# A change to a kernel

A Trainium2 kernel in raw Bass. Each change is traced through the code before it is run; then its result is given, and at the end why.

## The inputs

From the reference program:

~~~python
D_MODEL = 1024
BATCH = 1
SEQ = 512
DEPTH = 2
GRID_W = 64
NA_HEADS = 8
NA_HEAD_DIM = 64
NA_WIN_ROWS = 8
NA_WIN_COLS = 16
NA_W = NA_HEADS * NA_HEAD_DIM
RET_HEADS = 4
RET_QK_DIM = 128
RET_V_DIM = 256
RET_CHUNK = 128
RET_QK_W = RET_HEADS * RET_QK_DIM
RET_V_W = RET_HEADS * RET_V_DIM
ROPE_BASE = 10000.0
IN_SIZES = (NA_W, NA_W, NA_W, RET_QK_W, RET_QK_W, RET_V_W, RET_V_W, D_MODEL, D_MODEL)
IN_SPLITS = tuple(int(s) for s in np.cumsum(IN_SIZES)[:-1])
D_IN = int(sum(IN_SIZES))
D_FF = 2816
CONV_W = 3
PLE_DIM = 256
LN_EPS = 1e-5
GN_EPS = 1e-6
DEEPNORM_ALPHA = (2.0 * DEPTH) ** 0.25
DEEPNORM_BETA = (8.0 * DEPTH) ** -0.25
DEPTH_2 = 1
D_MIX = D_MODEL
D_POOL = D_MIX // 2
D_SSM = D_MIX - D_POOL
POOL_WINDOWS = (2, 4, 8, 16)
N_POOL_GROUPS = len(POOL_WINDOWS)
POOL_GROUP = D_POOL // N_POOL_GROUPS
SSM_GROUP = 16
N_SSM_GROUPS = D_SSM // SSM_GROUP
SSM_STATE = 64
D_FF_2 = -(-8 * D_MODEL // (3 * 256)) * 256
RMS_EPS = 1e-6
DT_MIN = 1e-3
DT_MAX = 1e-1
def setup_inputs(seed=0):
    out = dict(first_inputs(seed))
    for name, value in second_inputs(seed + 1).items():
        if name != "x":
            out[name + "_2"] = value
    return out
def setup_inputs(seed=0):
    import zlib
    import numpy as np
    out = dict(_drawn_inputs(seed))
    spreads = {}
    factors = {'na_rpb': 48.0,
     'ret_decay_b': 21.408,
     'w_branch_a': 5.518,
     'conv_b': 8.0,
     'norm_mix_2': 6.115,
     'pool_scale_2': 6.814,
     'lam_re_2': 64.0,
     'lam_im_2': 42.6,
     'log_dt_2': 43.52,
     'b_re_2': 60.344,
     'b_im_2': 60.392,
     'c_re_2': 59.288,
     'c_im_2': 59.08,
     'b_glu_2': 200.0,
     'norm_ffn_2': 16.581,
     'norm_final_2': 22.443,
     'ret_decay_f': 23.848,
     'ln1_b': 8.0,
     'ln2_b': 8.0}
    for name, (base, spread) in spreads.items():
        noise = np.random.default_rng([zlib.crc32(name.encode()), seed]).standard_normal(out[name].shape)
        drawn = base * np.exp(spread * noise) if base else spread * noise
        out[name] = __import__('jax').numpy.asarray(drawn.astype(out[name].dtype))
    for name, factor in factors.items():
        out[name] = (out[name] * factor).astype(out[name].dtype)
    return out
~~~

## The kernel

This version passes the check below. Parts that the changes do not touch are left out, as marked.

~~~python
import concourse.bass as bass
from concourse import mybir
from contextlib import ExitStack
F32 = mybir.dt.float32
F32R = mybir.dt.float32r
ALU = mybir.AluOpType
ACT = mybir.ActivationFunctionType
P = 128
T = 512
D = 1024
KT = D // P
DEPTH = 2
GRID_W, ROWS, WIN_ROWS, WIN_COLS = 64, 8, 8, 16
NA_HEADS, NA_DH = 8, 64
CB = GRID_W // 16
RET_H, RET_DK, RET_DV = 4, 128, 256
FF = 2816
FT = FF // P
PLE_T = 2
ALPHA = (2.0 * DEPTH) ** 0.25
LN_EPS, GN_EPS, RMS_EPS = 1e-5, 1e-6, 1e-6
RING = 4
UT = 8
ATT_U, BR_U, OUT_U, PLE_U, UP_U, DOWN_U = 4 * 12, 2 * 8, 8, 10, 2 * FT, FT
ATT0 = 0
BR0 = ATT0 + ATT_U
OUT0 = BR0 + BR_U
PLE0 = OUT0 + OUT_U
UP0 = PLE0 + PLE_U
DOWN0 = UP0 + UP_U
# ... lines 31 to 33 left out
OUT_R0 = BR_R0 + 20
PLE_R0 = OUT_R0 + 8
UP_R0 = PLE_R0 + 12
DOWN_R0 = UP_R0 + 44
# ... lines 38 to 42 left out
MIX = DEPTH
MIN_U0, MP_U0, GLU_U0, MP2_U0, MS_U0, GU_U0 = 0, 8, 10, 12, 14, 18
MDOWN_U0 = GU_U0 + UP_U
MIX_U = MDOWN_U0 + DOWN_U
MIN_R0, WP_R0, MP_R0, GLU_R0, MP2_R0, MS_R0, GU_R0 = 0, 8, 12, 16, 20, 24, 32
# ... lines 48 to 53 left out
SG, SCH, SN = 32, 16, 64
# ... lines 55 to 58 left out
NORM_C, POOLS_C, SKIP_C, BGLU_C, HALF_C, QUART_C, INV_C = 0, 24, 28, 32, 36, 38, 42
MPAR = INV_C + SP_T * 16
# ... lines 61 to 65 left out
QUARTER_LO = QUARTER - QUARTER_HI - QUARTER_MID
LN2 = 0.6931471805599453
LN2_HI = 0.693359375
# ... lines 69 to 74 stand in the diff
def build(nc, a, out):
    ctx = ExitStack()
    with ctx:
        at = [nc.sbuf_base]
        def place(name, shape, dt=F32, offset=None):
            size = 4
            for s in shape[1:]:
                size *= s
            if offset is None:
                offset, at[0] = at[0], at[0] + (size + 31) // 32 * 32
            return nc.alloc_sbuf_tensor_at(name, shape, dt, offset=offset)
        def sem(name):
            return ctx.enter_context(nc.semaphore(name))
# ... lines 88 to 91 left out
        xh = place("xh", [P, KT, T], F32R)
        xl = place("xl", [P, KT, T], F32R)
# ... lines 94 to 96 left out
        mean_w = place("mean_w", [P, P])
        pick = place("pick", [P, 4, P])
        ln_eps = place("ln_eps", [P, 1])
        warm = place("warm", [P, 1])
        gn_eps = place("gn_eps", [P, 1])
        lnp = place("lnp", [P, DEPTH, 4, KT])
# ... lines 103 to 120 left out
        tmp_at = at[0]
# ... lines 122 to 130 left out
        bias = place("bias", [P, 2, 3 * P], offset=z_at + 12288)
# ... lines 132 to 144 left out
        d_tmp = place("d_tmp", [P, 7 * P], offset=tmp_at + 23552)
        d_tab = place("d_tab", [P, 7 * P])
        d_next = place("d_next", [P, 7 * P], offset=z_at - 4096)
# ... lines 148 to 153 stand in the diff
        g_lo = place("g_lo", [P, FT, T], F32R, offset=a_at + FT * T * 4)
        at[0] = max(at[0], a_at + 2 * FT * T * 4)
        z_sum_at = at[0]
        z_sum = place("z_sum", [P, T])
# ... lines 158 to 163 left out
        mpar = place("mpar", [P, MPAR])
# ... lines 165 to 185 left out
        rstd_2 = place("rstd_2", [P, T], offset=a_at + 4096)
# ... lines 187 to 189 left out
        rstd_1 = place("rstd_1", [P, P], offset=a_at + 24576)
# ... lines 191 to 193 left out
        xm_hi = place("xm_hi", [P, KT, T], F32R, offset=a_at + 32768)
        xm_lo = place("xm_lo", [P, KT, T], F32R, offset=a_at + 49152)
# ... lines 196 to 205 left out
        rstd_3 = place("rstd_3", [P, T], offset=xh_at + KT * T * 4)
# ... lines 207 to 215 left out
        assert at[0] <= nc.sbuf_usable_end, (at[0], nc.sbuf_usable_end)
        psum = ctx.enter_context(nc.psum_tensor("psum", [P, 8, T], F32))
        bank = [psum[:, i, :] for i in range(8)]
# ... lines 219 to 224 stand in the diff
        unit_used = sem("unit_used")
        mid_done = sem("mid_unit_result_done")
        bank_free = [sem(f"unit_bank_free{i}") for i in range(2)]
# ... lines 228 to 230 left out
        x_hi, x_lo = sem("x_hi"), sem("x_lo")
# ... lines 232 to 238 left out
        dterm_copy, dtab_moved = sem("decay_rates_copied"), sem("decay_table_moved")
        dterm, dtab_ready = sem("decay_terms"), sem("decay_table_ready")
# ... lines 241 to 246 left out
        rope_in, rope_sin, rope_cos, rope_ready = (sem(f"rope_{n}") for n in ("in", "sin", "cos", "ready"))
        o_done, gn_stat, gn_aggr = sem("ret_out_done"), sem("gn_stats"), sem("gn_aggr")
        std_ready, ginv_ready, o_norm = sem("gn_std"), sem("gn_inv"), sem("ret_out_normed")
        ot_done, ot_read = sem("ret_out_turned"), sem("yb_ready")
# ... lines 251 to 259 stand in the diff
        p_in, p_hi_s, p_lo_s = sem("p_in"), sem("p_hi_done"), sem("p_lo_done")
        ple_term, zpre = sem("ple_term"), sem("z_pre_ready")
        conv_mid, conv_left = sem("conv_centre"), sem("conv_left")
        gelu_done, glu_done = sem("gelu_done"), sem("glu_done")
        g_hi_s, g_lo_s = sem("g_hi_done"), sem("g_lo_done")
# ... lines 265 to 293 left out
        def free_before(L, r, i=0):
            return L * (LAYER_R // 2) + i + r // 2 + 1
        def after_result(L, r, i=0):
            return bank_free[r % 2], free_before(L, r, i) + 1
# ... lines 298 to 352 left out
        def _(pool):
            def low_part(n, s):
                pool.wait_ge(hi_done, n * RING + (s + 1))
                pool.tensor_tensor(w_lo[s][:, :, :], stage[s][:, :, :], w_hi[s][:, :, :].bitcast(F32),
                                   ALU.subtract).then_inc(lo_done, 1)
# ... lines 358 to 528 left out
            low_parts(30, 32)
            def add_tile(total, tiles, k, summed, before, ready):
                pool.wait_ge(*ready)
# ... lines 532 to 549 stand in the diff
                        low_part(n, s)
                pool.wait_ge(mean_done, 2 * L + 1)
                k = 1
# ... lines 553 to 562 stand in the diff
            def b_powers():
                pool.wait_ge(wb_in, 16)
                ar, ai = abar[:, 0, :, :], abar[:, 1, :, :]
# ... lines 566 to 636 left out
        def _(pe):
            def passes(dst, lhs, rhs, start, stop, swapped=False):
                for n, (i, j) in enumerate(((0, 0), (0, 1), (1, 0))):
                    mm = pe.matmul(dst, lhs[i], rhs[j], start=start and n == 0, stop=stop and n == 2)
                return mm
            def take_unit(L, u, i=0):
                pe.wait_ge(lo_done, L * LAYER_U + i + u + 1)
            def take_bank(L, r, i=0):
                pe.wait_ge(bank_free[r % 2], free_before(L, r, i))
                return U_BANK[r % 2]
# ... lines 647 to 656 stand in the diff
                return xh[:, k, :], xl[:, k, :]
            def first_units(L, u, r, x_done, ui=0, ri=0, parts=x_parts, inside=lambda k: None):
                lag = 2
                for k in range(KT + lag):
                    inside(k)
                    for i in range(2):
                        c = k - lag * i
                        if not 0 <= c < KT:
                            continue
                        if c == 0:
                            take_unit(L, u + i, ui)
                            take_bank(L, r + i, ri)
                        if i == 0:
                            pe.wait_ge(x_lo, x_done + (c + 1))
                        mm = passes(U_BANK[(r + i) % 2][:, :], wt(u + i, c), parts(c), c == 0, c == KT - 1)
                        if c == KT - 1:
                            mm.then_inc(unit_used, 1)
# ... lines 674 to 787 left out
            def branches(L, i):
                ui, ri = i * 8, i * 5
# ... lines 790 to 793 left out
                for m in range(4):
# ... lines 795 to 798 left out
                    for k in range(4):
                        mm = passes(dst[:, :], wt(u, 4 * (m % 2) + k), (ya_hi[:, k, :], ya_lo[:, k, :]), k == 0, k == 3)
                    mm.then_inc(unit_used if m % 2 else mid_done, 1)
# ... lines 802 to 812 stand in the diff
                return mm
            def mean_square(n, total, last):
# ... lines 815 to 817 left out
                pe.wait_ge(squared, n * KT + KT)
                square_sum(last, False, True).then_inc(square_mean, 1)
            def spread(n, rs):
                pe.wait_ge(lrstd, n + 1)
                for i in range(4):
                    mm = pe.matmul(S_BANK[0][:, i * P:(i + 1) * P], pick[:, i, :], rs[:, 0:P], start=True, stop=True)
# ... lines 824 to 830 stand in the diff
            def out_proj(L):
# ... lines 832 to 849 stand in the diff
                    feature_unit(L, PLE0 + 1 + m, PLE_R0 + m, x_parts)
                take_unit(L, PLE0 + 9)
                for m in range(4):
                    dst = take_bank(L, PLE_R0 + KT + m)
# ... lines 854 to 864 stand in the diff
                            pe.wait_ge(*split(k))
                        mm = passes(dst[:, :], wt(u0 + i // UT, i % UT), (g_hi[:, k, :], g_lo[:, k, :]), k == 0, k == FT - 1)
                        if i % UT == UT - 1:
                            mm.then_inc(unit_used, 1)
                        elif k == FT - 1:
                            mm.then_inc(mid_done, 1)
            def conv_kernel(q):
                for c in range(2):
                    for m in range(4):
                        r0 = m * 2 * SCH
                        mm = pe.matmul(T_BANK[0][r0:r0 + 2 * SCH, q * 2 * SCH * BT:(q + 1) * 2 * SCH * BT], b_st[:, c, 4 * q + m, :],
# ... lines 876 to 890 stand in the diff
                def xm_parts(k):
                    return xm_hi[:, k, :], xm_lo[:, k, :]
                def in_unit(m, dst):
                    take_unit(MIX, MIN_U0 + m)
                    for k in range(KT):
                        mm = passes(dst[:, :], wt(MIN_U0 + m, k), xm_parts(k), k == 0, k == KT - 1)
                    mm.then_inc(unit_used, 1)
                def block_inputs(q):
# ... lines 899 to 901 left out
                    for j in range(BT):
                        for c in range(2):
                            for k in range(4):
                                r0 = k * 2 * SCH
# ... lines 906 to 935 left out
                def half_units(u0, r0, count, ready, parts):
                    for m in range(2 * count):
# ... lines 938 to 941 left out
                        for k in range(SP_T):
                            pe.wait_ge(*ready(k))
                            mm = passes(dst[:, :], wt(u, 4 * (m % 2) + k), parts(k), k == 0, k == SP_T - 1)
                        mm.then_inc(unit_used if m % 2 else mid_done, 1)
# ... lines 946 to 953 stand in the diff
                spread(n0, rstd_1)
                in_unit(3, O_BANK)
# ... lines 956 to 1010 left out
        def _(act):
            def round_ahead(L, u, i=0):
                n = u + 3
                s = n % RING
                act.wait_ge(landed[s], (L * (LAYER_U // RING) + n // RING + 1) * 16 + i * (16 // RING))
                act.wait_ge(unit_used, L * LAYER_U + i + (u + 1))
                act.activation(w_hi[s][:, :, :], stage[s][:, :, :], ACT.Copy).then_inc(hi_done, 1)
# ... lines 1018 to 1105 left out
            def branches(L, i):
# ... lines 1107 to 1115 left out
                for m in range(4):
                    round_ahead(L, BR0 + 4 + m, ui)
                    act.wait_ge(merged, it * 4 + (m + 1))
                    act.activation(merged_p[:, bass.ds(i * 4 + m, 1), :].rearrange("p s n -> p (s n)"),
                                   m_tmp[m % 2][:, :], ACT.Copy).then_inc(merged_hi, 1)
            def split_branch_inputs(L):
                act.wait_ge(ya_ready, L * 4 + 4)
                act.wait_ge(ot_read, L * 8 + 10)
                act.activation(ya_hi[:, :, :], ya[:, :, :], ACT.Copy).then_inc(br_hi, 1)
                for h in range(2):
# ... lines 1126 to 1149 stand in the diff
                for k in range(KT):
                    b = lnp[:, bass.ds(L, 1), 2 * which + 1, k]
                    act.wait_ge(normed, n * KT + (k + 1))
                    if not to_mixer:
                        act.activation(xh[:, k, :], p_sig[k % 4][:, :], ACT.Identity, bias=b).then_inc(x_hi, 1)
                    act.activation(z[:, k, :], p_sig[k % 4][:, :], ACT.Identity, bias=b).then_inc(x_ready, 1)
                    if to_mixer and k:
                        mixer_high(k - 1)
                if to_mixer:
# ... lines 1159 to 1165 stand in the diff
                    if m >= 4:
                        act.wait_ge(zpre, L * 8 + (m - 3))
                    act.activation(p_sig[m % 4][:, :], U_BANK[m % 2][:, :], ACT.Sigmoid).then_inc(bank_free[m % 2], 1)
                round_ahead(L, PLE0 + 9)
            def up(L, j):
                it = L * FT + j * 2
                for c in range(2):
                    for half, buf in ((0, conv_a), (1, conv_b)):
# ... lines 1174 to 1177 left out
                        act.activation(buf[c][:, :], U_BANK[half][:, :], ACT.Identity,
                                       scale=convp[:, bass.ds(L, 1), 1, ch].rearrange("p l c -> p (l c)"),
                                       bias=convp[:, bass.ds(L, 1), 3, ch].rearrange("p l c -> p (l c)")).then_inc(conv_mid, 1)
# ... lines 1181 to 1185 left out
            def root(n, dst, ready):
                act.wait_ge(*ready)
                act.wait_ge(rms_set, 1)
                act.activation(dst[:, 0:P], S_BANK[1][:, 0:P], ACT.Sqrt, bias=rms_eps[:, :]).then_inc(lstd, 1)
# ... lines 1190 to 1194 left out
            def mixer():
# ... lines 1196 to 1210 left out
                def pool_out(g):
                    scale = mpar[:, POOLS_C + g:POOLS_C + g + 1]
# ... lines 1213 to 1215 left out
                def gelu_high(q):
# ... lines 1217 to 1222 left out
                    act.activation(yg_hi[:, q, :], y, ACT.Copy).then_inc(yg_hi_s, 1)
                for k in range(KT):
                    square(n0, k, sq_1, (x_ready, (n0 - 1) * KT + (k + 1)))
# ... lines 1226 to 1232 stand in the diff
                act.wait_ge(kernel_done, SP_T)
                for h in range(4):
                    act.activation(k_conv[:, :, :, h * 2 * SCH:(h + 1) * 2 * SCH].rearrange("p q k n -> p (q k) n"),
                                   T_BANK[0][:, 0:SP_T * BT * 2 * SCH].rearrange("p (a n) -> p a n", n=2 * SCH), ACT.Copy,
                                   scale=mpar[:, QUART_C + h:QUART_C + h + 1]).then_inc(kernel_ready, 1)
# ... lines 1238 to 1251 left out
                for m in range(SP_T):
# ... lines 1253 to 1259 left out
                    act.activation(glu_sig[m % 2][:, :], U_BANK[m % 2][:, :], ACT.Sigmoid,
                                   bias=mpar[:, BGLU_C + m:BGLU_C + m + 1]).then_inc(bank_free[m % 2], 1)
                ahead(MP2_U0)
                for m in range(SP_T):
                    act.wait_ge(y_ssm, m + 1)
                    act.activation(mix_hi[:, SP_T + m, :], u_all[:, SP_T + m, :], ACT.Copy).then_inc(mix_hi_s, 1)
                ahead(MP2_U0 + 1)
                sqrt_table()
                for m in range(KT):
                    if m % 2 == 0:
                        ahead(MS_U0 + m // 2)
# ... lines 1271 to 1277 stand in the diff
                        round_ahead(MIX, u, j * 4)
                        act.wait_ge(bank_free[0], free_before(MIX, GU_R0 + 2 * c, j * 2) + 1)
# ... lines 1280 to 1286 left out
                for u in range(DOWN_U):
                    ahead(MDOWN_U0 + u)
                    while sq_m < KT and ((sq_m + 1) * FT - 1) // UT < u:
                        square(n0 + 2, sq_m, sq_3, after(MDOWN_R0 + sq_m))
# ... lines 1291 to 1297 stand in the diff
            act.wait_ge(consts_set, 2)
            act.activation(warm[:, :], ln_eps[:, :], ACT.Copy)
            def first_high(n):
                act.wait_ge(landed[n], 16)
                act.activation(w_hi[n][:, :, :], stage[n][:, :, :], ACT.Copy).then_inc(hi_done, 1)
# ... lines 1303 to 1317 left out
            for L in range(DEPTH):
# ... lines 1319 to 1324 left out
                act.dma_start(p_raw[:, :, :], a["p"][bass.ds(L, 1)].rearrange("s p k n -> p (s k) n")).then_inc(p_in, 16)
# ... lines 1326 to 1328 left out
                for k in range(KT):
                    round_ahead(L, OUT0 + k)
# ... lines 1331 to 1336 stand in the diff
                    up(L, j)
                sqrt_table()
                if L == DEPTH - 1:
                    act.dma_start(c_st[:], a["c_st"]).then_inc(c_in, 16)
                else:
                    act.wait_ge(g_lo_s, (L + 1) * FT)
# ... lines 1343 to 1345 left out
                for k in range(DOWN_U):
                    round_ahead(L, DOWN0 + k)
                    if L == DEPTH - 1 and k == DOWN_U - 4:
# ... lines 1349 to 1354 stand in the diff
        def _(dve):
            def unit_result(L, u, i=0):
                dve.wait_ge(unit_used, L * LAYER_U + i + (u + 2))
            def decay_table(it, d_tab, d_tmp):
                dve.tensor_copy(lg_now, decay[:, :, bass.ds(it, 1)].rearrange("p d s -> p (d s)")).then_inc(dterm_copy, 1)
# ... lines 1360 to 1364 left out
            def attention(L, t, last=False):
                it = L * 4 + t
                ui, ri = t * 12, t * 6
# ... lines 1368 to 1497 left out
            def branches(L, i):
# ... lines 1499 to 1509 left out
                for m in range(4):
# ... lines 1511 to 1516 left out
                    dve.tensor_tensor(merged_p[:, bass.ds(i * 4 + (8 + m), 1), :].rearrange("p s n -> p (s n)"), m_tmp[m % 2][:, :],
                                      merged_p[:, bass.ds(i * 4 + m, 1), :].rearrange("p s n -> p (s n)").bitcast(F32),
                                      ALU.subtract).then_inc(merged_lo, 1)
# ... lines 1520 to 1534 stand in the diff
                        dve.tensor_tensor(p_lo[:, :, :], p_raw[:, :, :], p_hi[:, :, :].bitcast(F32), ALU.subtract).then_inc(p_lo_s, 1)
# ... lines 1536 to 1566 stand in the diff
                    sig = p_sig[m % 4]
                    gate = PLE_R0 + m
                    dve.wait_ge(bank_free[gate % 2], free_before(L, gate) + 1)
# ... lines 1570 to 1582 left out
            def up(L, j):
                it = L * FT + j * 2
                for c in range(2):
# ... lines 1586 to 1597 left out
                    dve.wait_ge(bank_free[1], free_before(L, UP_R0 + 2 * c + 1, j * 2) + 1)
                    dve.tensor_tensor(conv_b[c][:, :], conv_a[c][:, :], conv_b[c][:, :], ALU.mult).then_inc(glu_done, 1)
                    dve.wait_ge(g_hi_s, it + (c + 1))
                    g = bass.ds(j * 2 + c, 1)
                    dve.tensor_tensor(g_lo[:, g, :].rearrange("p s n -> p (s n)"), conv_b[c][:, :],
# ... lines 1603 to 1608 stand in the diff
                        unit_result(L, DOWN0 + last // UT)
# ... lines 1610 to 1616 stand in the diff
                    if L == DEPTH - 1 and m == 0:
                        c_first()
                    if L == DEPTH - 1 and m in (1, 2):
# ... lines 1620 to 1944 left out
    rows, cols = np.arange(ROWS), np.arange(16)
# ... lines 1946 to 1948 left out
    spread = table[:, :, dr[:, None, None, :, None], dc[None, :, :, None, :] + 16]
# ... lines 1950 to 1961 left out
        first = np.clip(q - WIN_COLS // 2, 0, GRID_W - WIN_COLS)
# ... lines 1963 to 2006 left out
~~~

## The check

Each version is built for the chip and then run in the instruction-level simulator with its race detector on. The run must end, and the outputs must be finite and agree with the reference within bounds. A version can fail by a data race, a semaphore race, a deadlock, NaN or inf, wrong values, a read of memory that it has not written, or a refusal by the build. The simulator fills memory that was never written with NaN and refuses most reads of bytes that still belong to an earlier tile. The race detector takes semaphore waits and drains, with what follows from them, as order. Queue order serves between TensorE's matmuls and transposes, except in the row-tile case below; on another engine it does not order a compute instruction's write after an earlier compute instruction's read, whatever the distance. It also counts as data races, when nothing orders them, two engines on one PSUM bank and 32-partition quadrant, reads included; two matmuls from different row tiles of one tiling mode into one bank and quadrant; and two Pool instructions in which different Q7 cores both read or both write the same 16 partitions, the cores being counted from each operand's start partition. A wait on an engine's compute instruction covers its earlier compute instructions. Most reads of SBUF or PSUM bytes last written under another tensor's name are refused, padding included.

## Change 1, to the kernel above

~~~diff
--- before.py
+++ after.py
@@ -69,6 +69,9 @@
 LN2_LO = LN2 - LN2_HI
 ROUND = 1.5 * 2.0 ** 23
 EXP_MAX, EXP_MIN = 88.0, -87.0
+OUT_ORDER, OUT_EARLY = (0, 1, 6, 7, 2, 3, 4, 5), 6
+DOWN_ORDER, DOWN_EARLY = (0, 1, 7, 2, 3, 4, 5, 6), 7
+LN_ADDS = OUT_EARLY - 1 + DOWN_EARLY - 1
 EXP_C = [1 / 5040, 1 / 720, 1 / 120, 1 / 24, 1 / 6, 1 / 2, 1.0]
 SIN_C = [1 / 362880, -1 / 5040, 1 / 120, -1 / 6]
 COS_C = [-1 / 3628800, 1 / 40320, -1 / 720, 1 / 24, -1 / 2]
@@ -148,6 +151,7 @@
         d_next_tmp = place("d_next_tmp", [P, 7 * P], offset=z_at - 8192)
         m_tmp = [place(f"m_tmp{i}", [P, T], offset=z_at + 2048 * i) for i in range(2)]
         sq = [place(f"sq{i}", [P, T], offset=a_at + 8192 + 2048 * i) for i in range(4)]
+        sq_out = [place(f"sq_out{i}", [P, T], offset=tmp_at + 2048 * i) for i in range(KT)]
         rstd = place("rstd", [P, T], offset=a_at + 16384)
         p_sig = [place(f"p_sig{i}", [P, T], offset=a_at + 18432 + 2048 * i) for i in range(4)]
         g_hi = place("g_hi", [P, FT, T], F32R, offset=a_at)
@@ -219,6 +223,9 @@
         U_BANK, S_BANK, T_BANK, Y_BANK, O_BANK = bank[0:2], bank[2:4], bank[4:6], bank[6], bank[7]
         V_BANKS = psum[:, 2:6, :]
         PLE_BANK = (*T_BANK, Y_BANK, O_BANK)
+        SQ_BANK = (T_BANK[1], Y_BANK)
+        C_BANK, R_BANK, SHIFT_BANK = S_BANK[0], S_BANK[0], S_BANK[1]
+        LN_SQ, LN_SHIFT = U_BANK[0][:, 0:P], S_BANK[1][:, 0:P]
         landed = [sem(f"unit_landed{i}") for i in range(RING)]
         hi_done = sem("unit_hi_done")
         lo_done = sem("unit_lo_done")
@@ -251,9 +258,12 @@
         sig_ready = sem("silu_sigmoid")
         br_hi, br_lo = sem("branch_in_hi"), sem("branch_in_lo")
         merged, merged_hi, merged_lo = sem("merged"), sem("merged_hi"), sem("merged_lo")
-        z_joined, mean_done, centred = sem("z_joined"), sem("mean_done"), sem("centred")
+        z_joined, mean_done, centred = sem("z_joined"), sem("early_mean_done"), sem("centred")
+        sq_added, moments_done, shift_done = sem("early_square_added"), sem("ln_square_mean_done"), sem("late_mean_done")
+        shift_sq, shift_kept, var_ready = sem("late_mean_squared"), sem("late_mean_kept"), sem("ln_variance")
+        shift_spread, shifted = sem("late_mean_spread"), sem("ln_shifted")
         z_summed, sq_summed, square_mean = sem("z_summed"), sem("squares_summed"), sem("square_mean_done")
-        squared, sq_used = sem("squared"), sem("square_used")
+        squared = sem("squared")
         rstd_spread = sem("rstd_spread")
         lstd, lrstd, normed = sem("ln_std"), sem("ln_rstd"), sem("ln_normed")
         x_ready = sem("x_ready")
@@ -532,18 +542,30 @@
                 if k > 1:
                     pool.wait_ge(summed, before + (k - 1))
                 pool.tensor_tensor(total[:, :], tiles(0) if k == 1 else total[:, :], tiles(k), ALU.add).then_inc(summed, 1)
+            def x_low(n, k):
+                pool.wait_ge(x_hi, n * KT + (KT + k + 1))
+                pool.wait_ge(x_ready, n * KT + (k + 1))
+                tt(xl[:, k, :], z[:, k, :], xh[:, k, :].bitcast(F32), ALU.subtract).then_inc(x_lo, 1)
             z_tile = lambda k: z[:, k, :]
             for L in range(DEPTH):
                 base = L * LAYER_U // RING
-                with pool.Fori(base + (0 if L else 8), base + OUT0 // RING + 1) as n:
+                if L:
+                    for s in range(RING - 1):
+                        low_part(base, s)
+                    for k in range(KT):
+                        x_low(2 * L - 1, k)
+                    low_part(base, RING - 1)
+                with pool.Fori(base + (1 if L else 8), base + OUT0 // RING + 1) as n:
                     for s in range(RING):
                         low_part(n, s)
                 if L:
-                    pool.wait_ge(mean_done, 2 * L)
+                    pool.wait_ge(moments_done, 2 * L)
                 for k in range(KT):
+                    if 1 <= k < OUT_EARLY:
+                        add_tile(z_sum, z_tile, k, z_summed, L * LN_ADDS, after_result(L, OUT_R0 + k))
                     low_part(base + OUT0 // RING + 1 + k // RING, k % RING)
-                    if 1 <= k < KT - 1:
-                        add_tile(z_sum, z_tile, k, z_summed, 2 * L * (KT - 2), after_result(L, OUT_R0 + k))
+                for k in range(KT):
+                    x_low(2 * L, k)
                 down_round = DOWN0 // RING + 1
                 with pool.Fori(base + OUT0 // RING + 3, base + down_round) as n:
                     for s in range(RING):
@@ -553,10 +575,10 @@
                 for u in range(down_round * RING, LAYER_U):
                     low_part(base + u // RING, u % RING)
                     if k < KT - 1 and (u == LAYER_U - 1 or DOWN0 + ((k + 1) * FT - 1) // UT + RING <= u):
-                        add_tile(z_sum, z_tile, k, z_summed, (2 * L + 1) * (KT - 2), after_result(L, DOWN_R0 + k))
+                        add_tile(z_sum, z_tile, k, z_summed, L * LN_ADDS + OUT_EARLY - 1, after_result(L, DOWN_R0 + k))
                         k += 1
                 for k in range(k, KT - 1):
-                    add_tile(z_sum, z_tile, k, z_summed, (2 * L + 1) * (KT - 2), after_result(L, DOWN_R0 + k))
+                    add_tile(z_sum, z_tile, k, z_summed, L * LN_ADDS + OUT_EARLY - 1, after_result(L, DOWN_R0 + k))
             mixer_round = DEPTH * LAYER_U // RING
             def mixer_low(u):
                 low_part(mixer_round + u // RING, u % RING)
@@ -647,10 +669,11 @@
             def wt(u, k):
                 s = u % RING
                 return w_hi[s][:, k, :], w_lo[s][:, k, :]
-            def feature_unit(L, u, r, rhs, ui=0, ri=0):
+            def feature_unit(L, u, r, rhs, ui=0, ri=0, inside=lambda k: None):
                 take_unit(L, u, ui)
                 dst = take_bank(L, r, ri)
                 for k in range(KT):
+                    inside(k)
                     mm = passes(dst[:, :], wt(u, k), rhs(k), k == 0, k == KT - 1)
                 mm.then_inc(unit_used, 1)
             def x_parts(k):
@@ -802,11 +825,22 @@
                 pe.wait_ge(br_lo, L * 3 + 3)
                 for m in range(4):
                     feature_unit(L, BR0 + 4 + m, BR_R0 + 6 + m, lambda k: (yb_hi[:, k, :], yb_lo[:, k, :]), ui, ri)
-            def mean(n, ready):
-                pe.wait_ge(z_summed, n * (KT - 2) + (KT - 2))
-                pe.matmul(S_BANK[0][:, :], mean_w[:, :], z_sum[:, :], start=True, stop=False)
+            def early_mean(n, adds):
+                pe.wait_ge(z_summed, adds)
+                pe.matmul(C_BANK[:, :], mean_w[:, :], z_sum[:, :], start=True, stop=True).then_inc(mean_done, 1)
+            def ln_moment(dst, tile, first=False, last=False):
+                for i in range(4):
+                    mm = pe.matmul(dst[32 * i:32 * i + 32, :], mean_w[:, 0:32], tile[:, i * P:(i + 1) * P], start=first, stop=last)
+                return mm
+            def ln_spread(dst, rows, ready, done):
                 pe.wait_ge(*ready)
-                pe.matmul(S_BANK[0][:, :], mean_w[:, :], z[:, KT - 1, :], start=False, stop=True).then_inc(mean_done, 1)
+                for i in range(4):
+                    mm = pe.matmul(dst[:, i * P:(i + 1) * P], pick[:, i, :], rows, start=True, stop=True)
+                mm.then_inc(done, 1)
+            def spread_shift(n):
+                ln_spread(SHIFT_BANK, rstd[:, P:2 * P], (shift_kept, n + 1), shift_spread)
+            def spread_scale(n):
+                ln_spread(R_BANK, rstd[:, 0:P], (lrstd, n + 1), rstd_spread)
             def square_sum(tile, first, last):
                 for i in range(4):
                     mm = pe.matmul(S_BANK[1][32 * i:32 * i + 32, 0:P], mean_w[:, 0:32], tile[:, i * P:(i + 1) * P], start=first, stop=last)
@@ -824,7 +858,9 @@
                 mm.then_inc(rstd_spread, 1)
             def square_term(n, k, squares):
                 pe.wait_ge(squared, n * KT + (k + 1))
-                square_sum(squares[k % len(squares)], k == 0, k == KT - 1).then_inc(sq_used, 1)
+                mm = square_sum(squares[k % len(squares)], k == 0, k == KT - 1)
+                if k == KT - 1:
+                    mm.then_inc(square_mean, 1)
             def variance(n, squares):
                 for k in range(KT):
                     square_term(n, k, squares)
@@ -832,18 +868,40 @@
                 def merged_parts(k):
                     pe.wait_ge(merged_lo, L * 8 + (k + 1))
                     return merged_p[:, k, :], merged_p[:, 8 + k, :]
+                n = 2 * L
+                squares = [k for k in OUT_ORDER if k < KT - 1]
+                def mean_inside(k):
+                    if k == 5:
+                        early_mean(n, L * LN_ADDS + OUT_EARLY - 1)
+                def squares_inside(k):
+                    if k == 6:
+                        pe.wait_ge(bank_free[0], free_before(L, PLE_R0))
+                        for c in range(4):
+                            pe.wait_ge(squared, n * KT + (c + 1))
+                            ln_moment(LN_SQ, sq_out[squares[c]], first=c == 0)
                 for m in range(KT):
-                    feature_unit(L, OUT0 + m, OUT_R0 + m, merged_parts)
-                mean(L * 2, after_result(L, OUT_R0 + KT - 1))
-                variance(L * 2, sq)
-                pe.wait_ge(p_lo_s, L + 1)
-                take_unit(L, PLE0)
-                for m in range(4):
-                    if m == 2:
-                        spread(L * 2, rstd)
+                    feature_unit(L, OUT0 + m, OUT_R0 + m, merged_parts,
+                                 inside=mean_inside if m == KT - 2 else squares_inside if m == KT - 1 else lambda k: None)
+                def product(m):
                     for k in range(PLE_T):
                         mm = passes(PLE_BANK[m][:, :], wt(PLE0, PLE_T * m + k), (p_hi[:, k, :], p_lo[:, k, :]), k == 0, k == PLE_T - 1)
                     mm.then_inc(unit_used if m == 3 else mid_done, 1)
+                for c in range(4, KT - 1):
+                    pe.wait_ge(squared, n * KT + (c + 1))
+                    ln_moment(LN_SQ, sq_out[squares[c]])
+                pe.wait_ge(centred, n * KT + (OUT_ORDER.index(6) + 1))
+                ln_moment(LN_SHIFT, z[:, 6, :], first=True)
+                pe.wait_ge(*after_result(L, OUT_R0 + KT - 1))
+                ln_moment(LN_SHIFT, z[:, 7, :], last=True).then_inc(shift_done, 1)
+                pe.wait_ge(squared, n * KT + KT)
+                ln_moment(LN_SQ, sq_out[7], last=True).then_inc(moments_done, 1)
+                pe.wait_ge(p_lo_s, L + 1)
+                take_unit(L, PLE0)
+                product(0)
+                spread_shift(n)
+                spread_scale(n)
+                for m in range(1, 4):
+                    product(m)
             def ple(L):
                 first_units(L, PLE0 + 1, PLE_R0, (L * 2 + 1) * KT)
                 for m in range(2, KT):
@@ -854,11 +912,12 @@
                     for k in range(PLE_T):
                         mm = passes(dst[:, :], wt(PLE0 + 9, PLE_T * m + k), (p_hi[:, k, :], p_lo[:, k, :]), k == 0, k == PLE_T - 1)
                     mm.then_inc(unit_used if m == 3 else mid_done, 1)
-            def down(L, u0, r0, split):
+            def down(L, u0, r0, split, inside=lambda i: None):
                 for m in range(KT):
                     dst = take_bank(L, r0 + m)
                     for k in range(FT):
                         i = m * FT + k
+                        inside(i)
                         if i % UT == 0:
                             take_unit(L, u0 + i // UT)
                         if m == 0:
@@ -876,15 +935,26 @@
                                        c_pow[:, 4 * q + m, c, 0:BT, :].rearrange("p k n -> p (k n)"), start=c == 0, stop=c == 1)
                 mm.then_inc(kernel_done, 1)
             def down_layer(L):
-                down(L, DOWN0, DOWN_R0, lambda k: (g_lo_s, L * FT + (k + 1)))
-                mean(L * 2 + 1, after_result(L, DOWN_R0 + KT - 1))
+                n = 2 * L + 1
+                def mean_inside(i):
+                    if i == (KT - 1) * FT + 4:
+                        early_mean(n, (L + 1) * LN_ADDS)
+                down(L, DOWN0, DOWN_R0, lambda k: (g_lo_s, L * FT + (k + 1)), mean_inside)
                 if L == DEPTH - 1:
                     pe.wait_ge(c_ready, 2 * BT + 2)
                     pe.wait_ge(b_in, 16)
                     conv_kernel(0)
+                pe.wait_ge(bank_free[0], free_before(L + 1, 0))
+                pe.wait_ge(sq_added, (L + 1) * (DOWN_EARLY - 1))
+                ln_moment(LN_SQ, z_sum, first=True)
+                pe.wait_ge(*after_result(L, DOWN_R0 + KT - 1))
+                ln_moment(LN_SHIFT, z[:, 7, :], first=True, last=True).then_inc(shift_done, 1)
+                pe.wait_ge(squared, n * KT + KT)
+                ln_moment(LN_SQ, sq[0], last=True).then_inc(moments_done, 1)
+                if L == DEPTH - 1:
                     conv_kernel(1)
-                variance(L * 2 + 1, sq)
-                spread(L * 2 + 1, rstd)
+                spread_shift(n)
+                spread_scale(n)
             def mixer():
                 n0 = MIX * 2
                 by_place = lambda x: x.rearrange("p (b j) -> p b j", j=BT)
@@ -946,8 +1016,15 @@
                 pool_mix = ((lambda k: (mix_lo_s, k + 1)), (lambda k: (mix_hi[:, k, :], mix_lo[:, k, :])))
                 ssm_mix = ((lambda k: (mix_lo_s, SP_T + k + 1)), (lambda k: (mix_hi[:, SP_T + k, :], mix_lo[:, SP_T + k, :])))
                 ssm_y = ((lambda k: (yg_lo_s, k + 1)), (lambda k: (yg_hi[:, k, :], yg_lo[:, k, :])))
-                first_units(MIX, MIN_U0, MIN_R0, n0 * KT, parts=xm_parts)
-                in_unit(2, Y_BANK)
+                for u in range(3):
+                    take_unit(MIX, MIN_U0 + u)
+                dst = [take_bank(MIX, MIN_R0), take_bank(MIX, MIN_R0 + 1), Y_BANK]
+                for k in range(KT):
+                    pe.wait_ge(x_lo, n0 * KT + (k + 1))
+                    for u in range(3):
+                        mm = passes(dst[u][:, :], wt(MIN_U0 + u, k), xm_parts(k), k == 0, k == KT - 1)
+                        if k == KT - 1:
+                            mm.then_inc(unit_used, 1)
                 variance(n0, sq_1)
                 conv_kernel(2)
                 conv_kernel(3)
@@ -1126,24 +1203,37 @@
                     act.activation(yb_hi[:, 4 * h:4 * h + 4, :], yb[:, 4 * h:4 * h + 4, :], ACT.Copy).then_inc(br_hi, 1)
             def sqrt_table():
                 act.activation(warm[:, :], ln_eps[:, :], ACT.Sqrt)
+            def square_out(L, c):
+                n, k = 2 * L, OUT_ORDER[c]
+                act.wait_ge(centred, n * KT + (c + 1))
+                act.activation(sq_out[k][:, :], z[:, k, :], ACT.Square).then_inc(squared, 1)
+            def square_down(L, c):
+                n, k = 2 * L + 1, DOWN_ORDER[c]
+                act.wait_ge(centred, n * KT + (c + 1))
+                if k == 0:
+                    act.activation(z_sum[:, :], z[:, k, :], ACT.Square).then_inc(squared, 1)
+                else:
+                    if k > 2:
+                        act.wait_ge(sq_added, L * (DOWN_EARLY - 1) + (k - 2))
+                    act.activation(SQ_BANK[k % 2][:, :], z[:, k, :], ACT.Square).then_inc(squared, 1)
             def norm(L, which):
                 n = L * 2 + which
                 to_mixer = n == DEPTH * 2 - 1
-                if which and not to_mixer:
-                    act.wait_ge(dterm, (L * 4 + 4) * 3 + 3)
-                    act.wait_ge(mean_done, n + 1)
-                    act.activation(d_tab[:, :], d_next[:, :], ACT.Copy).then_inc(dtab_moved, 1)
-                for k in range(KT):
-                    act.wait_ge(centred, n * KT + (k + 1))
-                    if k >= 4:
-                        act.wait_ge(sq_used, n * KT + (k - 3))
-                    act.activation(sq[k % 4][:, :], z[:, k, :], ACT.Square).then_inc(squared, 1)
+                act.wait_ge(*after_result(L, (DOWN_R0 if which else OUT_R0) + KT - 1))
+                act.activation((sq[0] if which else sq_out[7])[:, :], z[:, 7, :], ACT.Square).then_inc(squared, 1)
+                act.wait_ge(shift_kept, n + 1)
+                act.activation(rstd[:, 2 * P:3 * P], rstd[:, P:2 * P], ACT.Square).then_inc(shift_sq, 1)
+                act.wait_ge(var_ready, n + 1)
+                act.activation(rstd[:, 0:P], rstd[:, 3 * P:4 * P], ACT.Sqrt, bias=ln_eps[:, :]).then_inc(lstd, 1)
                 if to_mixer:
+                    round_ahead(MIX, MIN_U0)
                     act.dma_start(w_b[:, BT - 1, :, :, :], a["w_b"]).then_inc(wb_in, 16)
                     act.dma_start(w_pool[:], a["w_pool"]).then_inc(wp_in, 16)
-                    round_ahead(MIX, MIN_U0)
-                act.wait_ge(sq_used, n * KT + KT)
-                act.activation(rstd[:, 0:P], S_BANK[1][:, 0:P], ACT.Sqrt, bias=ln_eps[:, :]).then_inc(lstd, 1)
+                elif which:
+                    act.wait_ge(dterm, (L * 4 + 4) * 3 + 3)
+                    act.activation(d_tab[:, :], d_next[:, :], ACT.Copy).then_inc(dtab_moved, 1)
+                else:
+                    round_ahead(L, PLE0)
                 def mixer_high(k):
                     act.wait_ge(x_ready, n * KT + (k + 1))
                     act.activation(xm_hi[:, k, :], z[:, k, :], ACT.Copy, scale=mpar[:, NORM_C + k:NORM_C + k + 1]).then_inc(x_hi, 1)
@@ -1159,7 +1249,6 @@
                     mixer_high(KT - 1)
                 act.wait_ge(x_ready, n * KT + KT)
             def ple(L):
-                round_ahead(L, PLE0)
                 for m in range(KT):
                     round_ahead(L, PLE0 + 1 + m)
                     unit_result(L, PLE0 + 1 + m)
@@ -1226,7 +1315,7 @@
                 ahead(1)
                 b_apart(BT - 1)
                 b_apart(BT - 2)
-                root(n0, rstd_1, (sq_used, n0 * KT + KT))
+                root(n0, rstd_1, (square_mean, 1))
                 ahead(2)
                 for j in range(BT - 3, -1, -1):
                     b_apart(j)
@@ -1271,7 +1360,7 @@
                     square(n0 + 1, m, sq_2, after(MS_R0 + m))
                     act.activation(xh[:, m, :], z[:, m, :], ACT.Copy,
                                    scale=mpar[:, NORM_C + KT + m:NORM_C + KT + m + 1]).then_inc(x_hi, 1)
-                root(n0 + 1, rstd_2, (square_mean, 1))
+                root(n0 + 1, rstd_2, (square_mean, 2))
                 with act.Fori(0, FT // 2) as j:
                     for c in range(2):
                         u = GU_U0 + 2 * c
@@ -1291,7 +1380,7 @@
                         sq_m += 1
                 for m in range(sq_m, KT):
                     square(n0 + 2, m, sq_3, after(MDOWN_R0 + m))
-                root(n0 + 2, rstd_3, (square_mean, 2))
+                root(n0 + 2, rstd_3, (square_mean, 3))
             act.sem_inc(bank_free[0], 1)
             act.sem_inc(bank_free[1], 1)
             act.dma_start(stage[1][:, :, :].rearrange("p t n -> p (t n)"), a["w"][1]).then_inc(landed[1], 16)
@@ -1331,6 +1420,9 @@
                     if k == 0:
                         act.wait_ge(p_in, L * 16 + 16)
                         act.activation(p_hi[:, :, :], p_raw[:, :, :], ACT.Copy).then_inc(p_hi_s, 1)
+                for c in range(KT):
+                    if OUT_ORDER[c] < KT - 1:
+                        square_out(L, c)
                 norm(L, 0)
                 ple(L)
                 with act.Fori(0, FT // 2) as j:
@@ -1349,6 +1441,10 @@
                         act.wait_ge(phase_c, LEVELS + 1)
                         act.wait_ge(phase_s, LEVELS + 1)
                         act.dma_start(b_st[:], a["b_st"]).then_inc(b_in, 16)
+                    if k >= DOWN_U - 2:
+                        for c in range(5) if k == DOWN_U - 2 else range(5, KT):
+                            if DOWN_ORDER[c] < KT - 1:
+                                square_down(L, c)
                 norm(L, 1)
             mixer()
         @block.vector
@@ -1520,15 +1616,34 @@
             def residual_out(L):
                 def join(k):
                     dve.tensor_tensor(z[:, k, :], xh[:, k, :].bitcast(F32), xl[:, k, :].bitcast(F32), ALU.add).then_inc(z_joined, 1)
+                n = 2 * L
+                def centre(k):
+                    if k == KT - 1:
+                        dve.wait_ge(z_joined, L * KT + KT)
+                    elif k == KT - 2:
+                        dve.wait_ge(*after_result(L, OUT_R0 + k))
+                    scale = KT / OUT_EARLY / (ALPHA if k == KT - 1 else 1.0)
+                    dve.scalar_tensor_tensor(out=z[:, k, :], in0=C_BANK[:, :], scalar=-scale, in1=z[:, k, :],
+                                             op0=ALU.mult, op1=ALU.add).then_inc(centred, 1)
                 dve.wait_ge(merged_lo, L * 8 + 8)
                 join(0)
                 for k in range(KT):
                     if k < KT - 1:
                         join(k + 1)
+                    if k == KT - 2:
+                        dve.wait_ge(mean_done, n + 1)
+                        for c in OUT_ORDER[:2]:
+                            centre(c)
                     unit_result(L, OUT0 + k)
-                    dve.wait_ge(z_joined, L * KT + (k + 1))
+                    if k < KT - 1:
+                        dve.wait_ge(z_joined, L * KT + (k + 1))
+                    else:
+                        dve.wait_ge(centred, n * KT + KT)
                     dve.scalar_tensor_tensor(out=z[:, k, :], in0=z[:, k, :], scalar=ALPHA,
                                              in1=U_BANK[k % 2][:, :], op0=ALU.mult, op1=ALU.add).then_inc(bank_free[k % 2], 1)
+                    if k == KT - 2:
+                        for c in OUT_ORDER[2:]:
+                            centre(c)
                     if k == 1:
                         dve.wait_ge(p_hi_s, L + 1)
                         stand(dve, dve_passed)
@@ -1536,31 +1651,41 @@
             def norm(L, which):
                 n = L * 2 + which
                 to_mixer = n == DEPTH * 2 - 1
-                dve.wait_ge(mean_done, n + 1)
-                for k in range(KT):
-                    dve.tensor_tensor(z[:, k, :], z[:, k, :], S_BANK[0][:, :], ALU.subtract).then_inc(centred, 1)
+                dve.wait_ge(shift_done, n + 1)
+                dve.tensor_copy(rstd[:, P:2 * P], LN_SHIFT).then_inc(shift_kept, 1)
+                dve.wait_ge(moments_done, n + 1)
+                dve.wait_ge(shift_sq, n + 1)
+                dve.tensor_tensor(rstd[:, 3 * P:4 * P], LN_SQ, rstd[:, 2 * P:3 * P], ALU.subtract).then_inc(var_ready, 1)
                 dve.wait_ge(lstd, n + 1)
                 dve.reciprocal(rstd[:, 0:P], rstd[:, 0:P]).then_inc(lrstd, 1)
-                dve.wait_ge(rstd_spread, n + 1)
-                def low(k):
+                def shift(k):
+                    if k == 0:
+                        dve.wait_ge(shift_spread, n + 1)
+                    dve.tensor_tensor(z[:, k, :], z[:, k, :], SHIFT_BANK[:, :], ALU.subtract).then_inc(shifted, 1)
+                def scale(k):
+                    if k == 0:
+                        dve.wait_ge(rstd_spread, n + 1)
+                    elif k >= 4:
+                        dve.wait_ge(x_ready, n * KT + (k - 3))
+                    dve.wait_ge(shifted, n * KT + (k + 1))
+                    dve.scalar_tensor_tensor(out=p_sig[k % 4][:, :], in0=z[:, k, :], scalar=lnp[:, bass.ds(L, 1), 2 * which, k],
+                                             in1=R_BANK[:, :], op0=ALU.mult, op1=ALU.mult).then_inc(normed, 1)
+                def mixer_low(k):
                     dve.wait_ge(x_hi, n * KT + (KT + k + 1))
-                    if to_mixer:
-                        dve.scalar_tensor_tensor(out=xm_lo[:, k, :], in0=z[:, k, :], scalar=mpar[:, NORM_C + k:NORM_C + k + 1],
-                                                 in1=xm_hi[:, k, :].bitcast(F32), op0=ALU.mult, op1=ALU.subtract).then_inc(x_lo, 1)
-                    else:
-                        dve.scalar_tensor_tensor(out=xl[:, k, :], in0=p_sig[k % 4][:, :], scalar=lnp[:, bass.ds(L, 1), 2 * which + 1, k],
-                                                 in1=xh[:, k, :].bitcast(F32), op0=ALU.add, op1=ALU.subtract).then_inc(x_lo, 1)
-                lag = 2 if to_mixer else 1
-                for k in range(KT + lag):
-                    if k < KT:
-                        if k >= 4:
-                            dve.wait_ge(x_ready, n * KT + (k - 3))
-                            if not to_mixer:
-                                dve.wait_ge(x_lo, n * KT + (KT + k - 3))
-                        dve.scalar_tensor_tensor(out=p_sig[k % 4][:, :], in0=z[:, k, :], scalar=lnp[:, bass.ds(L, 1), 2 * which, k],
-                                                 in1=S_BANK[0][:, :], op0=ALU.mult, op1=ALU.mult).then_inc(normed, 1)
-                    if k >= lag:
-                        low(k - lag)
+                    dve.scalar_tensor_tensor(out=xm_lo[:, k, :], in0=z[:, k, :], scalar=mpar[:, NORM_C + k:NORM_C + k + 1],
+                                             in1=xm_hi[:, k, :].bitcast(F32), op0=ALU.mult, op1=ALU.subtract).then_inc(x_lo, 1)
+                lag = 2
+                shift(0)
+                shift(1)
+                for k in range(KT):
+                    scale(k)
+                    if k + 2 < KT:
+                        shift(k + 2)
+                    if to_mixer and k >= lag:
+                        mixer_low(k - lag)
+                if to_mixer:
+                    for k in range(KT - lag, KT):
+                        mixer_low(k)
             def ple(L):
                 dve.wait_ge(x_ready, L * 2 * KT + KT)
                 for m in range(KT):
@@ -1603,6 +1728,28 @@
                                       g_hi[:, g, :].rearrange("p s n -> p (s n)").bitcast(F32), ALU.subtract).then_inc(g_lo_s, 1)
             def residual_down(L):
                 done = 0
+                n = 2 * L + 1
+                def centre(k):
+                    if k == KT - 1:
+                        dve.wait_ge(zpre, L * KT + KT)
+                    elif k == KT - 2:
+                        dve.wait_ge(*after_result(L, DOWN_R0 + k))
+                    dve.scalar_tensor_tensor(out=z[:, k, :], in0=C_BANK[:, :], scalar=-KT / DOWN_EARLY, in1=z[:, k, :],
+                                             op0=ALU.mult, op1=ALU.add).then_inc(centred, 1)
+                def add_square(k):
+                    added = L * (DOWN_EARLY - 1) + (k - 1)
+                    dve.wait_ge(squared, n * KT + (k + 1))
+                    if k > 1:
+                        dve.wait_ge(sq_added, added)
+                    dve.tensor_tensor(z_sum[:, :], SQ_BANK[k % 2][:, :], z_sum[:, :], ALU.add).then_inc(sq_added, 1)
+                def centre_early():
+                    dve.wait_ge(mean_done, n + 1)
+                    for c, k in enumerate(DOWN_ORDER):
+                        centre(k)
+                        if c >= 4:
+                            add_square(c - 3)
+                    for k in range(KT - 3, KT - 1):
+                        add_square(k)
                 for m in range(KT):
                     last = (m + 1) * FT - 1
                     if last % UT == UT - 1:
@@ -1610,7 +1757,11 @@
                     else:
                         done += 1
                         dve.wait_ge(mid_done, L * LAYER_M + (DOWN_M0 + done))
+                    if m == KT - 1:
+                        dve.wait_ge(centred, n * KT + KT)
                     dve.tensor_tensor(z[:, m, :], z[:, m, :], U_BANK[m % 2][:, :], ALU.add).then_inc(bank_free[m % 2], 1)
+                    if m == KT - 2:
+                        centre_early()
                     if L < DEPTH - 1 and m == 1:
                         dve.wait_ge(delta_in, L * 16 + 32)
                         decay_table(L * 4 + 4, d_next, d_next_tmp)
~~~

### Trace

1. Hunks in order.
- Constants: `OUT_ORDER`, `OUT_EARLY` = 6, `DOWN_ORDER`, `DOWN_EARLY` = 7, `LN_ADDS` = 5 + 6 = 11.
- `sq_out`: eight tiles of 2048 bytes at `tmp_at`, by offset.
- PSUM names: `SQ_BANK` is banks 5 and 6, `C_BANK` and `R_BANK` bank 2, `SHIFT_BANK` bank 3, `LN_SQ` bank 0 and `LN_SHIFT` bank 3, each 128 columns.
- Semaphores: several added, `sq_used` removed.
- Pool: `x_low` writes `xl` from `z`; the adds into `z_sum` are recounted.
- PE: early mean, moment and spread matmuls; the mixer's first three units go tile by tile.
- ACT: squares move ahead of `norm`; `round_ahead(L, PLE0)` moves into `norm`; `root` waits are recounted.
- DVE: early centring, square adds, late shift, scale.

2. Arithmetic. At the output projection `z_sum` holds tiles 0 to 5, so `C_BANK` is their sum over 1024, and `KT / OUT_EARLY` = 8/6 makes it their mean. Tile 7 is centred before its multiplication by `ALPHA`, hence the division by `ALPHA`. Centred tiles 0 to 5 sum to zero, so `LN_SHIFT` needs only tiles 6 and 7. At the down projection the scale is 8/7 and only tile 7 is left. The variance is `LN_SQ` minus the squared shift, which agrees.

3. Does `unit_used` deadlock? `squares_inside` makes PE wait for `squared` inside unit OUT0+7, while ACT squares only after `round_ahead(L, OUT0 + 7)`, which waits for `u+1`. `unit_result` waits for `u + 2`, so the count has an offset of one and `round_ahead(u)` needs only unit u-1. That also fits a ring of four with n = u + 3. ACT therefore needs only unit OUT0+6, and there is no cycle.

4. Unit OUT0+6: `early_mean(n, L * LN_ADDS + 5)` at k = 5. Pool's adds k = 1..5 need DVE results up to tile 5, which need unit OUT0+5. Pool's low parts for units OUT0+6 and OUT0+7 come at k = 2 and 3, before adds 4 and 5. DVE waits for `mean_done` at k = 6 after result 5. It then centres tiles 0 and 1, takes result 6, and centres 6, 7, 2..5. The chain runs forward.

5. Down: 8 × 22 = 176 products, and `mean_inside` fires at i = 7·22 + 4 = 158. Tile 6 ends at i = 153 through `mid_done`. Pool's sixth add follows low part DOWN0+21, whose high part comes from `round_ahead(DOWN0+18)`, needing unit 17 (i up to 143). The total is 5 + 6 = 11 = `LN_ADDS`. ACT's squares follow `round_ahead(DOWN0+20)`, which needs unit 19 (i up to 159), just past the early mean. PE does not wait on squares before i = 175.

6. Squares at down: ACT order is 0, 1, 2, 3, 4, 5, 6, with k = 0 into `z_sum` and the others into `SQ_BANK[k % 2]`. The overwrite for k = 3 waits for `sq_added` at 1, which is `add_square(1)`. DVE's wait `n * KT + (k + 1)` matches that order. The adds are 1 to 4 inside the centring and then 5 and 6, giving 6, as PE's `(L + 1) * 6` asks. ACT's write of `z_sum` follows `centred`, hence `mean_done`, hence PE's read. `SQ_BANK` holds 4-byte data, and each DVE add has one PSUM input, which the Trainium skill's PSUM page allows.

7. Bank conflicts. On bank 0, PE waits `free_before(L, PLE_R0)` or `free_before(L + 1, 0)` before `LN_SQ`. The next writer, `first_units` or, after the last layer, the mixer's first three units, sees that count already met, so could it collide with DVE's read of `LN_SQ`? PE first waits for `x_lo`, and already for `lrstd`, which follows `var_ready`. That closes it. On bank 2, `spread_scale` waits `lrstd`, behind every centring read. On bank 3, `spread_shift` waits `shift_kept`. In the mixer `Y_BANK` is written after `x_lo`, long after `add_square`. `conv_kernel` keeps to bank 4 beside ACT's banks 5 and 6.

8. Accumulation flags. `ln_moment` writes four quadrants of one bank, each with its own `start`, and later calls have `start=False`. The feature unit interleaved with it is in bank 1. By the PSUM page a `first_mm` clears only its bank and quadrants, so neither group loses bits.

9. `norm`: `rstd` quarters 1, 2, 3 and 0 are written by DVE, ACT, DVE and ACT in turn, each read behind `shift_kept`, `shift_sq`, `var_ready` and `lstd`. At down `rstd` and `sq[0]` lie over `g_hi`; both are written after the last product. DVE's `shift` writes `z` after `moments_done`, behind all squares, and after PE's reads. `p_sig[k % 4]` is rewritten after `x_ready` k-3, and ACT's second read comes last. The `d_tab` copy lost its `mean_done` wait, but `var_ready` ahead of it is stronger.

10. Pool at norm 0: its last low part there is unit PLE0+3, from `round_ahead(L, PLE0)` in ACT's `norm` before the `x_hi` loop. That needs unit OUT0+7 only. At L = 1 Pool takes slots 0 to 2 (high parts done before `norm`), then `x_low`, then slot 3, whose high part follows `norm`. The layer has 148 units, a multiple of four. No cycle. The helper `tt` is not printed in Pool's scope; its definition would be in omitted lines.

11. `x_lo` counts: 8 initial, Pool adds 8 for each of n = 0, 1, 2, then DVE's `mixer_low` adds 8 from 32. PE's waits for 25..32 in `ple` separate the two writers.

12. `x_low` is a new read of `z`. After norm 0 the next write is DVE's in `ple`, behind `bank_free` from a sigmoid on a finished gate unit. That unit waited for all eight `x_lo`. After norm 1 of layer 0, `m_tmp` (z_at) and `bias` (z_at+12288, over tiles 6 and 7 if `z_at` is the start of `z`) reuse those bytes. `m_tmp` is behind PE products. The `bias` load and its wait are in omitted lines; if that load waits only for `x_ready`, it would race with Pool's read. The printed lines do not decide it.

13. `sq_out` covers `tmp_at` to +16384 while PE still reads `merged_p`. `d_tmp` at +23552 is clear of it; the other residents of that area are omitted. Each `sq_out` tile is written before PE reads it.

14. Mixer: `square_mean` now counts 1 for `variance(n0)`, and the roots ask 1, 2, 3. `squared` starts at 32 = n0·8. Three units share each `x_lo` wait, and `unit_used` rises in unit order at k = 7.

15. No fault is established in the printed lines. The riskiest new access is Pool's read of `z` in `x_low`, closed in norm 0 by the gate units' `x_lo` wait and only partly visible for layer 1's `bias`. The forecast is a pass, with a data race on `z` the main alternative.

Verdict before the run: it passes the check (chance of passing: 66 in 100).

### Result

The version passed the check. It also gave the right result on a Trainium2 chip.

## Why change 1 passed

A near version failed with a data race:

~~~text
PsumBankConflict: PSUM bank conflict (core 0): Activation READ(psum) and the earlier DVE READ(psum) both use PSUM bank 3, partitions 0-31, and nothing orders them: the earlier instruction is DVE instruction #418 and engine Activation is only synchronized with DVE instructions through #417.
Prior Instruction I-10141 : DVE TensorCopy wait:S[late_mean_done]>=1 out=[dt.float32@rstd_134_set+128:[[512, 128], [1, 128]]] in=[dt.float32@psum_set+1536:[[4096, 128], [1, 128]]]  update:S[late_mean_kept]++1
[cut]
~~~

From that version to this one:

~~~diff
--- before.py
+++ after.py
@@ -839,5 +839,4 @@
                 mm.then_inc(done, 1)
             def spread_shift(n):
-                pe.wait_ge(shift_sq, n + 1)
                 ln_spread(SHIFT_BANK, rstd[:, P:2 * P], (shift_kept, n + 1), shift_spread)
             def spread_scale(n):
@@ -1223,6 +1222,6 @@
                 act.wait_ge(*after_result(L, (DOWN_R0 if which else OUT_R0) + KT - 1))
                 act.activation((sq[0] if which else sq_out[7])[:, :], z[:, 7, :], ACT.Square).then_inc(squared, 1)
-                act.wait_ge(shift_done, n + 1)
-                act.activation(rstd[:, 2 * P:3 * P], LN_SHIFT, ACT.Square).then_inc(shift_sq, 1)
+                act.wait_ge(shift_kept, n + 1)
+                act.activation(rstd[:, 2 * P:3 * P], rstd[:, P:2 * P], ACT.Square).then_inc(shift_sq, 1)
                 act.wait_ge(var_ready, n + 1)
                 act.activation(rstd[:, 0:P], rstd[:, 3 * P:4 * P], ACT.Sqrt, bias=ln_eps[:, :]).then_inc(lstd, 1)
~~~

The near version broke at the late mean in `norm`. `LN_SHIFT` is `S_BANK[1][:, 0:P]`, PSUM bank 3, and two engines need its value: DVE keeps it in `rstd[:, P:2 * P]`, and ACT squares it.

In the near version ACT ran `act.wait_ge(shift_done, n + 1)` and squared `LN_SHIFT` straight from PSUM. DVE's `dve.tensor_copy(rstd[:, P:2 * P], LN_SHIFT)` waits for the same `shift_done`. Both reads were thus released by one PE increment, and neither engine waited for the other. The message names this: an Activation read and the DVE TensorCopy, which waits on `late_mean_done` and increments `late_mean_kept`, both on bank 3, partitions 0-31.

The deciding rule is in the check and on the PSUM page: two engines on one bank and quadrant collide, reads against reads included.

This version has `act.wait_ge(shift_kept, n + 1)` and squares `rstd[:, P:2 * P]`. ACT no longer touches bank 3 there, and its SBUF read follows the copy. PE's `spread_shift` rewrites bank 3 only after `shift_kept`, so with ACT's PSUM read gone the near version's extra `shift_sq` wait in `spread_shift` is not needed. `LN_SQ` in bank 0 is read by DVE alone.

The trace in hindsight. The forecast was right. Step 9 decided it: it orders the `rstd` quarters through `shift_kept`, `shift_sq`, `var_ready` and `lstd`, and step 7 closes the bank 3 rewrite with `shift_kept`. Neither step says outright that ACT must not read `LN_SHIFT` beside DVE, the near version's fault.

Step 10's count is right: "unit PLE0+3, from `round_ahead(L, PLE0)`" is Pool's last low part before `x_low` at norm 0. The loop there runs eight low parts, from round `base + OUT0 // RING + 1`. OUT0 is 64, so these are units 68 to 75; PLE0 is 72, and PLE0+3 = 75 does come out. So the number holds.

The pass settles the doubts of steps 12 and 13 about `bias` and `tmp_at` for the checker; those, and `tt` in step 10, rested on left-out lines.

To carry over. When a change makes a second engine use a small PSUM result, check whether both engines read the bank behind the same producer's semaphore; having the second engine read the first one's SBUF copy, behind that copy's semaphore, removes the conflict.
